# A change to a kernel

A Trainium2 kernel in raw Bass. Each change is traced through the code before it is run; then its result is given, and at the end why.

## The inputs

From the reference program:

~~~python
D_MODEL = 1024
BATCH = 1
SEQ = 1024
DEPTH = 2
DEC_BATCH = 8
DEC_SEQ = 8
PAST_LEN = 512
PAGE_SIZE = 128
N_MIXERS = 2
N_GDN = (DEPTH + 1) // 2
N_NSA = DEPTH // 2
GDN_HEADS = 8
GDN_DK = 128
GDN_DV = 128
GDN_CONV = 4
GDN_CHUNK = 64
GDN_QKV = GDN_HEADS * (2 * GDN_DK + GDN_DV)
GDN_IN = GDN_QKV + GDN_HEADS * GDN_DV + 2 * GDN_HEADS
NSA_HEADS = 16
NSA_KV_GROUPS = 2
NSA_HPG = NSA_HEADS // NSA_KV_GROUPS
NSA_DH = 64
NSA_KV_DIM = NSA_KV_GROUPS * NSA_DH
CMP_LEN = 32
CMP_STRIDE = 16
CMP_HID = 256
SEL_BLOCK = 64
SEL_TOP = 16
WINDOW = 512
Q_BLOCK = 128
NSA_IN = NSA_HEADS * NSA_DH + 6 * NSA_KV_DIM + 3 * NSA_HEADS
D_FF = ((-(-8 * D_MODEL // 3) + 255) // 256) * 256
RMS_EPS = 1e-6
L2_EPS = 1e-6
NEG_BIG = -1e30
kernel_name = 'hybrid_gdn_nsa_decoder_step'
~~~

The reference program's inputs, by name, type and shape:

~~~text
x_prompt: float32 [1, 1024, 1024]
x_sample: float32 [8, 8, 1024]
cache_nsa_kv: float32 [1, 40, 128, 4, 2, 64]
cache_nsa_win: float32 [1, 8, 512, 2, 2, 64]
state_gdn: float32 [1, 8, 8, 128, 128]
state_gdn_conv: float32 [1, 8, 3, 3072]
page_table: int32 [8, 4]
norm1_w: float32 [2, 1024]
norm2_w: float32 [2, 1024]
final_norm_w: float32 [1024]
gdn_w_in: float32 [1, 1024, 4112]
gdn_conv_w: float32 [1, 4, 3072]
gdn_A_log: float32 [1, 8]
gdn_dt_bias: float32 [1, 8]
gdn_norm_w: float32 [1, 128]
gdn_w_out: float32 [1, 1024, 1024]
nsa_w_in: float32 [1, 1024, 1840]
nsa_pe_k: float32 [1, 32, 64]
nsa_pe_v: float32 [1, 32, 64]
nsa_cmp_w1_k: float32 [1, 2048, 256]
nsa_cmp_w2_k: float32 [1, 256, 64]
nsa_cmp_w1_v: float32 [1, 2048, 256]
nsa_cmp_w2_v: float32 [1, 256, 64]
nsa_w_out: float32 [1, 1024, 1024]
ffn_w_in: float32 [2, 1024, 5632]
ffn_w_out: float32 [2, 2816, 1024]
~~~

## The kernel

This version passes the check below. Parts that the changes do not touch are left out, as marked.

~~~python
from contextlib import ExitStack
import numpy as np
import concourse.bass as bass
from concourse import mybir
F32 = mybir.dt.float32
I32 = mybir.dt.int32
ALU = mybir.AluOpType
ACT = mybir.ActivationFunctionType
AX = mybir.AxisListType
ds = bass.ds
P = 128
D = 1024
KD = D // P
TP = 1024
NB, TS = 8, 8
NS = NB * TS
NT = TP + NS
# ... lines 18 to 21 left out
DFF = 2816
KF = DFF // P
NH = 16
DH = 64
NPG = 4
NPHYS = 40
NCMP = 63
# ... lines 29 to 76 left out
def open_core(nc, ctx, io):
# ... lines 78 to 82 left out
    def sb(name, cols):
        return ctx.enter_context(nc.sbuf_tensor(name, [P, cols], F32))
# ... lines 85 to 87 left out
    c.xTf = c.xT.rearrange("p k t -> p (k t)")
# ... lines 89 to 91 left out
    c.W = 32900
# ... lines 93 to 100 left out
    c.at = 0
# ... lines 102 to 106 left out
def take(c, cols):
    a = c.work[:, c.at:c.at + cols]
    c.at += cols
    assert c.at <= c.W, c.at
    return a
# ... lines 112 to 124 left out
def sems(nc, ctx, c, *names):
    c.n += 1
    new = [nc.alloc_semaphore(f"{n}_{c.n}") for n in names]
    c.open_sems += new
    return new
# ... lines 130 to 134 left out
def load_stage(c):
    nc, io = c.nc, c.io
    c.at = 0
# ... lines 138 to 140 left out
    with ExitStack() as ctx:
        ld, ldc, tr, ev, zero, cpy = sems(nc, ctx, c, "loaded", "consts_loaded", "turned", "evacuated", "zeroed", "zero2")
        with nc.Block() as block:
# ... lines 144 to 164 left out
            def _(pe):
                pe.wait_ge(ldc, 16)
                pe.wait_ge(ld, 9 * 16)
                for n, (src, dst) in enumerate(jobs):
# ... lines 169 to 171 left out
                    pe.transpose(bank(c, n % 8)[:, 0:r], src, const(c, "ident")[0:r, 0:r]).then_inc(tr, 1)
            @block.vector
            def _(dve):
                for n, (src, dst) in enumerate(jobs):
                    dve.wait_ge(tr, n + 1)
                    w = dst.shape[1]
                    dve.tensor_copy(dst, bank(c, n % 8)[:, 0:w]).then_inc(ev, 1)
def norm_stage(c, which, out, base):
    nc = c.nc
    c.at = base
    sq = take(c, 2 * NT).rearrange("p (s t) -> p s t", s=2)
    rt = take(c, NT)
    with ExitStack() as ctx:
        sqr, ss, root, inv, done = sems(nc, ctx, c, "squared", "summed", "rooted", "inverted", "normed")
        acc = proj_psum(c, 0)
        with nc.Block() as block:
            @block.scalar
            def _(act):
                for k in range(KD):
                    if k >= 2:
                        act.wait_ge(ss, k - 1)
                    act.activation(sq[:, k % 2, :], c.xT[:, k, :], ACT.Square).then_inc(sqr, 1)
                act.wait_ge(ss, KD)
                for (o, w), a in zip(CH, acc):
                    act.activation(rt[:, o:o + w], a, ACT.Sqrt, bias=const(c, "eps"), scale=1.0 / D).then_inc(root, 1)
# ... lines 197 to 204 left out
            def _(dve):
                dve.wait_ge(root, 3)
                dve.reciprocal(rt[:, :], rt[:, :]).then_inc(inv, 1)
                dve.wait_ge(inv, 1)
                for k in range(KD):
                    dve.scalar_tensor_tensor(out=out[:, k, :], in0=c.xT[:, k, :], scalar=c.normw[:, which * 8 + k:which * 8 + k + 1],
                                             in1=rt[:, :], op0=ALU.mult, op1=ALU.mult).then_inc(done, 1)
def mm_tile(pe, dst, w, rhs, nk):
    for (o, n), a in zip(CH, dst):
        for k in range(nk):
            mm = pe.matmul(a, w[:, k, :], rhs[:, k, o:o + n], start=(k == 0), stop=(k == nk - 1))
    return mm
class Norm:
    def __init__(self, which, ssq, sq):
# ... lines 219 to 227 stand in the diff
                                    in1=p.sq[:, o:o + HT], op0=ALU.mult, op1=ALU.mult)
def square_sum(c, pe, p, half, b):
    for n in range(2):
        o = half * HT + n * SUB
        pe.matmul(bank(c, b + n)[:, 0:SUB], const(c, "ones"), p.ssq[:, o:o + SUB], start=True, stop=False)
        mm = pe.matmul(bank(c, b + n)[:, 0:SUB], const(c, "ones"), p.sq[:, o:o + SUB], start=False, stop=True)
    return mm
def root_of(c, act, p, half, b):
    o = half * HT
    return act.activation(p.sq[:, o:o + HT].rearrange("p (n t) -> p n t", n=2), bank(c, b, 2).rearrange("p (n t) -> p n t", n=2)[:, :, 0:SUB],
# ... lines 238 to 253 stand in the diff
                pe.wait_ge(normed, k + 1)
# ... lines 255 to 267 stand in the diff
            return b[0], b[4], b[3], b[2], b[1], b[5]
        return b[0], b[1], b[2], b[3], b[4], b[5]
    def load(self, sp, src, n, role):
        sem = (self.gl, self.ul, self.uh, self.gh)[role]
# ... lines 272 to 284 stand in the diff
        return bank(c, 4 * (n % 2) + a)[:, 0:SUB]
    def tokens(n, half):
        o = (n // PAIRS) * HT + half * SUB
        return slice(o, o + SUB)
    def x(n, row, half):
        return c.xT[:, 2 * (n % PAIRS) + row, tokens(n, half)]
# ... lines 291 to 313 stand in the diff
                    sp.wait_ge(s4, n)
# ... lines 315 to 322 stand in the diff
                    for k in range(hk):
                        mm = pe.matmul(acc(n, a), w[:, k, :], t[:, k, :], start=(first and k == 0), stop=(k == hk - 1), skip_group_check=True)
                    mm.then_inc(pd, 1)
                def step(n):
                    gl, ul, uh, gh, w1, w2 = ow.roles(n)
                    b11, b21, b22 = rhs[:, lo, tokens(n, 0)], rhs[:, hi, tokens(n, 0)], rhs[:, hi, tokens(n, 1)]
                    def product1():
                        pe.wait_ge(ow.gl, 16 * npc * (n + 1))
                        if n >= 2:
                            pe.wait_ge(x11, n - 1)
                        product(n, 0, gl, b11, True)
                    def product2():
                        pe.wait_ge(s2, n + 1)
                        pe.wait_ge(t2, n + 1)
                        if n >= 2:
                            pe.wait_ge(u2, n - 1)
                        product(n, 1, w2, ty, True)
                    def product4():
                        pe.wait_ge(s1, n + 1)
                        pe.wait_ge(t1, n + 1)
                        if n >= 2:
                            pe.wait_ge(x12, n - 1)
                        product(n, 3, w1, tx, True)
                    def product5():
                        pe.wait_ge(ow.gh, 16 * npc * (n + 1))
                        pe.wait_ge(cp, n + 1)
                        product(n, 0, gh, b21, False)
                    def product3():
                        pe.wait_ge(s3, n + 1)
# ... lines 352 to 358 stand in the diff
                        product(n, 3, w2, b22, False)
                    def product6():
                        pe.wait_ge(ow.uh, 16 * npc * (n + 1))
                        pe.wait_ge(t4, n + 1)
                        pe.wait_ge(x22b, n + 1)
                        product(n, 2, uh, ty, False)
                    product1()
                    if n == 0:
                        product5()
                    product2()
                    product4()
                    if n:
                        product5()
                    if n == PAIRS + 1:
                        pe.wait_ge(added, added_by(PAIRS - 1, 2))
                        pe.wait_ge(sqd, 4 * PAIRS)
                        pe.wait_ge(x11, n)
                        pe.wait_ge(u2, n)
                        square_sum(c, pe, p, 0, 0).then_inc(summed, 1)
# ... lines 378 to 380 left out
                for n in range(STEPS):
                    if n == PAIRS + 2:
                        pe.wait_ge(root, 1)
                    step(n)
            @block.vector
            def _(dve):
                def mix1(n):
                    dve.tensor_tensor(tx, rhs[:, lo, tokens(n, 1)], rhs[:, lo, tokens(n, 0)], ALU.subtract).then_inc(t1, 1)
                def mix2(n):
                    dve.wait_ge(t1, n + 1)
                    dve.tensor_tensor(ty, rhs[:, hi, tokens(n, 1)], tx, ALU.subtract).then_inc(t2, 1)
                def weights_of_first():
                    gl, ul, uh, gh, w1, w2 = ow.roles(0)
                    dve.wait_ge(ow.ul, 16 * npc)
                    dve.wait_ge(ow.uh, 16 * npc)
                    dve.tensor_tensor(w1, ul, uh, ALU.add).then_inc(s1, 1)
                    dve.wait_ge(ow.gl, 16 * npc)
                    dve.wait_ge(s1, 1)
                    dve.tensor_tensor(ul, gl, ul, ALU.subtract).then_inc(s3, 1)
# ... lines 400 to 443 stand in the diff
                    act.wait_ge(pd, done(n, 1))
                    if n:
                        act.wait_ge(pa, 3 * n)
                    act.activation(pu, acc(n, 0), ACT.Copy).then_inc(cp, 1)
                    pr = n % PAIRS
# ... lines 449 to 455 stand in the diff
                        root_of(c, act, p, 0, 0).then_inc(root, 1)
                    act.wait_ge(x12, n + 1)
                    act.wait_ge(added, added_by(n, 2) + 1)
                    act.activation(p.sq[:, tokens(n, 1)], x(n, 0, 1), ACT.Square).then_inc(sqd, 1)
                    act.wait_ge(x21, n + 1)
                    act.activation(p.sq[:, tokens(n, 0)], x(n, 1, 0), ACT.Square).then_inc(sqd, 1)
            @block.gpsimd
            def _(pool):
                def add_squares(n, which):
                    pool.wait_ge(sqd, 4 * n + which)
# ... lines 466 to 501 stand in the diff
    f = Nsa()
    f.hid = take(c, KF * NT)
    f.wb, f.s1, f.s2, f.s4, slots = [], [], [], [], []
    for j in range(2):
        slots.append(c.at)
        f.wb += [take(c, KD * P).rearrange("p (k f) -> p k f", k=KD) for _ in range(2)]
        for s in (f.s1, f.s2, f.s4):
            s.append(take(c, HK * P).rearrange("p (k f) -> p k f", k=HK))
    top = c.at
    f.p1, f.u2, f.u3 = [[take(c, SUB) for _ in range(2)] for _ in range(3)]
    f.sg = c.work[:, top:top + NT]
    HKF = KF // 2
    W = HKF * P
    o = slots[0]
    c.at = o + 2 * W + HKF * SUB
# ... lines 517 to 522 stand in the diff
def ffn_first_weights(c, layer):
    f = ffn_buffers(c)
    sem = sems(c.nc, None, c, *[f"{a}{j}" for a in ("gate_w_loaded", "up_w_loaded") for j in range(2)])
    c.in_flight = sem
    w_in = c.io["ffn_w_in"][layer].rearrange("(k p) f -> p k f", p=P)
    def issue(sp):
        for j in range(2):
            sp.dma_start(f.wb[2 * j], w_in[:, :, j * P:(j + 1) * P]).then_inc(sem[j], 16)
            sp.dma_start(f.wb[2 * j + 1], w_in[:, :, DFF + j * P:DFF + (j + 1) * P]).then_inc(sem[2 + j], 16)
    return sem, issue
def ffn_stages(c, layer, pre, before, which, after):
# ... lines 534 to 536 left out
    hid3 = hid.rearrange("p (k t) -> p k t", k=KF)
    w_in = io["ffn_w_in"][layer].rearrange("(k p) f -> p k f", p=P)
    w_out = io["ffn_w_out"][layer].rearrange("(k p) f -> p k f", p=P)
    park = nc.dram_tensor(f"ffn_parked_residual{layer}", (P, KD * NT), F32).ap()
    t1, t2, t3, t4 = [c.xTf[:, n * HK * HT:(n + 1) * HK * HT].rearrange("p (k t) -> p k t", k=HK) for n in range(4)]
    lo, hi = slice(0, HK), slice(HK, KD)
    b11, b12, b21, b22 = c.xn[:, lo, 0:HT], c.xn[:, lo, HT:NT], c.xn[:, hi, 0:HT], c.xn[:, hi, HT:NT]
    PAIRS = KF - 1
    assert PAIRS % 2 == 1
    def acc(a, n):
# ... lines 547 to 560 stand in the diff
            @block.sync
            def _(sp):
                sp.dma_start(park, c.xTf).then_inc(parked, 16)
                def reload(n, j):
                    sp.dma_start(wb[2 * j], w_in[:, :, ds(n * P + 2 * P, P)]).then_inc(gw[j], 16)
                    sp.dma_start(wb[2 * j + 1], w_in[:, :, ds(n * P + (2 * P + DFF), P)]).then_inc(uw[j], 16)
                sp.wait_ge(umm, 1)
                reload(0, 0)
                with sp.Fori(0, (PAIRS - 3) // 2) as i:
                    for j in range(2):
                        sp.wait_ge(mm, i * 28 + (14 * j + 14))
                        reload(i * 2 + (j + 1), (j + 1) % 2)
                sp.wait_ge(mm, 14 * (PAIRS - 2))
                reload(PAIRS - 2, 1)
                sp.wait_ge(mm, 14 * (PAIRS - 1))
                for role in (0, 3):
                    ow.load(sp, out_w, 0, role)
# ... lines 578 to 585 stand in the diff
                pe.wait_ge(uw[0], 16)
                mm_first(c, pe, before, [(proj_psum(c, 0), wb[0], gmm), (proj_psum(c, 1), wb[1], umm)], normed, summed)
                def product(a, n, w, t, first):
                    for k in range(HK):
                        ins = pe.matmul(acc(a, n), w[:, k, :], t[:, k, a * SUB:(a + 1) * SUB], start=(first and k == 0), stop=(k == HK - 1),
                                        skip_group_check=True)
                    ins.then_inc(mm, 1)
                def pair(n, slot):
                    g, u = wb[2 * slot], wb[2 * slot + 1]
                    pe.wait_ge(wmix, n * 4 + 4)
                    for a in range(2):
                        pe.wait_ge(av, n * 6 + (3 * a + 2))
                        pe.wait_ge(dv, n * 10 + (5 * a + 5))
                        product(a, 0, g[:, lo, :], b11, True)
                        product(a, 1, f.s2[slot], t2, True)
# ... lines 601 to 609 left out
                pe.wait_ge(silu, 2)
                pe.wait_ge(prod, 2)
# ... lines 612 to 616 left out
            def _(act):
                act.sem_inc(av, 6)
                act.wait_ge(summed, 1)
                root_of(c, act, before, 1, 6).then_inc(root, 1)
                act.wait_ge(gmm, 1)
                for o, n, a in proj_parts(c, 0):
                    act.activation(like(sg[:, o:o + n], a), a, ACT.Silu).then_inc(silu, 1)
                act.wait_ge(prod, 2)
                def part(n, a):
                    act.wait_ge(mm, n * 14 + (7 * a + 1))
                    act.wait_ge(pv, n * 4 + (2 * a + 1))
                    act.activation(f.p1[a], acc(a, 0), ACT.Copy).then_inc(av, 1)
                    act.wait_ge(mm, n * 14 + (7 * a + 5))
                    act.wait_ge(dv, n * 10 + (5 * a + 11))
                    act.activation(f.p1[a], acc(a, 0), ACT.Silu).then_inc(av, 1)
# ... lines 632 to 640 left out
            def _(dve):
# ... lines 642 to 653 left out
                for o, n, a in proj_parts(c, 3):
                    dve.tensor_tensor(like(hid[:, o:o + n], a), like(sg[:, o:o + n], a), a, ALU.mult).then_inc(prod, 1)
                def part(n, a):
                    dve.wait_ge(mm, n * 14 + (7 * a + 2))
                    dve.wait_ge(av, n * 6 + (3 * a + 7))
                    dve.tensor_tensor(f.u2[a], f.p1[a], acc(a, 1), ALU.add).then_inc(dv, 1)
# ... lines 660 to 662 left out
                    dve.tensor_tensor(f.u3[a], f.u2[a], acc(a, 2), ALU.add).then_inc(dv, 1)
                    dve.wait_ge(mm, n * 14 + (7 * a + 4))
                    dve.wait_ge(dv, n * 10 + (5 * a + 12))
                    dve.tensor_tensor(f.u3[a], f.u3[a], acc(a, 3), ALU.add).then_inc(dv, 1)
                    dve.wait_ge(mm, n * 14 + (7 * a + 6))
                    dve.tensor_tensor(hid_at(n, 0, a), f.u2[a], acc(a, 2), ALU.add).then_inc(dv, 1)
                    dve.wait_ge(mm, n * 14 + (7 * a + 7))
                    dve.tensor_tensor(hid_at(n, 1, a), f.u2[a], acc(a, 3), ALU.add).then_inc(dv, 1)
# ... lines 671 to 677 left out
            def _(pool):
                pool.sem_inc(pv, 4)
                def mix(n, slot, seen):
# ... lines 681 to 683 left out
                    pool.tensor_tensor(f.s1[slot], u[:, lo, :], u[:, hi, :], ALU.add).then_inc(wmix, 1)
                    pool.wait_ge(wmix, n * 4 + 1)
                    pool.tensor_tensor(f.s2[slot], f.s1[slot], g[:, lo, :], ALU.subtract).then_inc(wmix, 1)
                    pool.tensor_tensor(u[:, lo, :], g[:, lo, :], u[:, lo, :], ALU.subtract).then_inc(wmix, 1)
                    pool.wait_ge(wmix, n * 4 + 2)
                    pool.tensor_tensor(f.s4[slot], g[:, hi, :], f.s2[slot], ALU.subtract).then_inc(wmix, 1)
# ... lines 690 to 696 left out
                with pool.Fori(0, (PAIRS - 1) // 2) as i:
                    mix(i * 2 + 1, 0, i * 16 + 32)
                    for a in range(2):
                        part(i * 2, a)
                    mix(i * 2 + 2, 1, i * 16 + 32)
                    for a in range(2):
                        part(i * 2 + 1, a)
# ... lines 704 to 710 stand in the diff
def gate_stage(c):
    nc, io = c.nc, c.io
    c.at = 0
    wba = take(c, KD * 16).rearrange("p (k f) -> p k f", k=KD)
    row = take(c, 16)
    ba = take(c, 144)
    t1, t2, t3 = take(c, 72), take(c, 72), take(c, 72)
# ... lines 718 to 726 left out
    with ExitStack() as ctx:
        ld, z, pm, step, a1, pg, rt, rk, rst = sems(nc, ctx, c, "gate_inputs", "zeroed", "products", "vector_step", "scalar_step", "sums",
                                                    "rows_turned", "rows_kept", "rows_stored")
        with nc.Block() as block:
            @block.sync
            def _(sp):
                sp.dma_start(wba, io["gdn_w_in"][0].rearrange("(k p) f -> p k f", p=P)[:, :, 4096:4112]).then_inc(ld, 16)
                sp.dma_start(row[0:1, 0:8], io["gdn_dt_bias"]).then_inc(ld, 16)
                sp.dma_start(row[0:1, 8:16], io["gdn_A_log"]).then_inc(ld, 16)
# ... lines 736 to 745 left out
            def _(pe):
# ... lines 747 to 752 left out
                pe.matmul(bank(c, 1)[:, 0:16], const(c, "ones")[0:1, :], row[0:1, :], start=True, stop=True).then_inc(pm, 1)
# ... lines 754 to 818 left out
STEPS = [("p1", 0), ("p1", 1), ("p2", 0), ("p2", 1)]
# ... lines 820 to 841 left out
def step_of(count):
    done = 0
# ... lines 844 to 848 left out
class Turn:
    def __init__(self, parts, more):
        self.left = sorted(parts, key=lambda e: e[0]) if more else []
# ... lines 852 to 854 left out
class Group:
    def __init__(self, n, r, o, c0, up, banks):
        self.n, self.r, self.o, self.c0, self.up = n, r, o, c0, up
        self.X, self.Y, self.Z = [512 * b for b in banks]
def gdn_stage(c):
    nc, io = c.nc, c.io
    c.at = 0
# ... lines 862 to 875 left out
    park = nc.dram_tensor("parked_residual", (P, KD * NT), F32).ap()
# ... lines 877 to 909 left out
    with ExitStack() as ctx:
        names = ["parked", "states_loaded", "states_stored", "state_out", "rows_loaded"] + [f"w{j}_loaded" for j in range(2)]
        (parked, s0l, sns, sto, gl, *wl) = sems(nc, ctx, c, *names)
        (made, taken, hist, conv, sil, sqd, rooted, nconv, kq, vz, vt) = sems(
            nc, ctx, c, "unit_projected", "unit_taken", "history_set", "conv_done", "activated", "squared",
            "root_ready", "conv_rows_kept", "key_query_ready", "gate_ready", "values_ready")
# ... lines 916 to 920 left out
        (s1, sa1, sbv, s2, sltr, sx, sxrd, spr, spsr, syr, sxr, smlr, sscaled) = sems(
            nc, ctx, c, "s_turned", "s_tail_keys", "s_values", "s_products", "s_l_ready", "s_scores", "s_x_begun", "s_p_product",
            "s_p_copied", "s_y_product", "s_x_updated", "s_l_masked", "s_keys_scaled")
        (ksr, rr, ur, usr, dsr, str_) = sems(nc, ctx, c, "key_state", "rhs_ready", "u_product", "u_copied", "state_product", "state_ready")
        (kss, kstc, kst2, rs, u2, us2, um2, o2, oc2, sn2) = sems(
            nc, ctx, c, "s_key_state", "s_copied", "s_turned_back", "s_rhs", "s_u", "s_u_copied", "s_u_spread", "s_out", "s_decay", "s_states")
        (oc, osq, oss, ort, yd, dc, pc, first_step) = sems(
            nc, ctx, c, "o_copied", "o_squared", "o_summed", "o_rooted", "y_done", "vector_chain", "params_copied", "first_conv_chain")
        with nc.Block() as block:
# ... lines 930 to 1165 left out
            def _(act):
                act.wait_ge(parked, 16)
                act.sem_inc(ort, 1)
                def take_unit(n, j, m, peeled):
# ... lines 1170 to 1172 left out
                    acc = unit_acc(u, m)
# ... lines 1174 to 1188 left out
                def silu(n, j):
# ... lines 1190 to 1211 left out
                def root(n, j):
# ... lines 1213 to 1296 left out
            def _(dve):
# ... lines 1298 to 1321 left out
                def normed(n, j):
# ... lines 1323 to 1467 left out
            def _(pool):
                pool.wait_ge(parked, 16)
# ... lines 1470 to 1504 left out
                    turn.before("o2")
                for j in range(3):
                    conv_edges(0, j, True)
                with pool.Fori(0, HG - 1) as i:
                    head(i, True)
                head(HG - 1, False)
# ... lines 1511 to 1518 stand in the diff
    with ExitStack() as ctx:
        back0, back1, tr, ev, st_ = sems(nc, ctx, c, "first_residual_back", "residual_back", "turned", "evacuated", "conv_stored")
        with nc.Block() as block:
            @block.sync
            def _(sp):
                for role in (0, 3, 1, 2):
                    ow.load(sp, out_w, 0, role)
                sp.dma_start(c.xTf[:, 0:2 * NT], park[:, 0:2 * NT]).then_inc(back0, 16)
                sp.dma_start(c.xTf[:, 2 * NT:], park[:, 2 * NT:]).then_inc(back1, 16)
# ... lines 1528 to 1542 left out
    def after(sp):
        sp.wait_ge(st_, 32)
        issue(sp)
    out_stage(c, ow, out_w, 1, yT.rearrange("p (k t) -> p k t", k=HG), (0, 1, 2, 3), p, after, (back0, back1))
    return p, pre
def final_stage(c, before):
    nc, io = c.nc, c.io
    c.at = 0
    rows = take(c, 9 * D).rearrange("p (t d) -> p t d", t=9)
    jobs = [(t, k) for t in range(9) for k in range(KD)]
    with ExitStack() as ctx:
        tr, ev, st_, normed, summed, root, inv = sems(nc, ctx, c, "turned", "evacuated", "rows_stored", "normed", "squares_summed", "rooted",
                                                      "inverted")
        with nc.Block() as block:
            @block.tensor
            def _(pe):
                square_sum(c, pe, before, 1, 6).then_inc(summed, 1)
                for n, (t, k) in enumerate(jobs):
# ... lines 1561 to 1563 left out
                    if t * P + r > HT:
                        pe.wait_ge(normed, k + 1)
# ... lines 1566 to 1589 left out
    c.at = 0
# ... lines 1591 to 1603 left out
def nsa_weights(c):
    f = ffn_buffers(c)
    tiles = f.hid.rearrange("p (k t) -> p k t", k=KF)[:, KF - KD:KF]
# ... lines 1607 to 1610 left out
def nsa_first_weights(c):
    wb, wg = nsa_weights(c)
    sem = sems(c.nc, None, c, "query_w0_loaded", "query_w1_loaded", "gate_w_loaded")
# ... lines 1614 to 1620 left out
def nsa_project(c, a, pre, before):
# ... lines 1622 to 1628 left out
    with ExitStack() as ctx:
        mm0, mm1, free0, free1, kw0, kw1, normed, summed, root, inv = sems(
# ... lines 1631 to 1680 left out
    park = nc.dram_tensor("decode_gates", (NS, 48), F32).ap()
# ... lines 1682 to 1734 left out
def compress_stage(c, a):
    nc, io = c.nc, c.io
    c.at = a.free
    NPAIR = TP // 2 + NB * PAST // 2
    NW = NPAIR // 8
    LJ = 16
# ... lines 1741 to 1744 left out
    w2 = take(c, 4 * DH).rearrange("p (k n f) -> p k n f", k=2, n=2)
# ... lines 1746 to 1748 left out
    w1 = c.xnf[:, 4096:8192].rearrange("p (j f) -> p j f", j=LJ)
# ... lines 1750 to 1896 left out
def prompt_attention(c, a):
    nc = c.nc
    c.at = a.free
    QT = TP // P
# ... lines 1901 to 1970 left out
    with ExitStack() as ctx:
# ... lines 1972 to 1976 left out
        with nc.Block() as block:
            @block.tensor
            def _(pe):
# ... lines 1980 to 2026 left out
                def turns_of(k):
# ... lines 2028 to 2035 left out
                    for x, gr in enumerate(groups(k)):
                        if order[k, x] >= 3:
                            group_kept(*by_order[order[k, x] - 3])
                        for m, (n, g) in enumerate(gr):
                            src = pc[:, n, :] if kind == "c" else buf(k, g)[:, n * P:(n + 1) * P]
# ... lines 2041 to 2070 left out
            def _(dve):
# ... lines 2072 to 2079 left out
                def maxima(k):
                    t, kind, i = steps[k]
                    for g in range(2):
                        dve.wait_ge(sc[g], k + 1)
                        if kind == "c":
                            s3 = scores_at(k, g)[:, 0:QT * NCMP].rearrange("p (i n) -> p i n", i=QT)
# ... lines 2086 to 2199 left out
def sample_attention(c, a):
# ... lines 2201 to 2205 left out
    c.at = a.free
# ... lines 2207 to 2222 left out
    with ExitStack() as ctx:
# ... lines 2224 to 2228 left out
        with nc.Block() as block:
# ... lines 2230 to 2326 left out
            def _(dve):
# ... lines 2328 to 2344 left out
                def keep(b, x):
# ... lines 2346 to 2349 left out
                    lo = 0
                    while lo < len(ws):
                        hi = lo
# ... lines 2353 to 2355 left out
                        lo = hi
# ... lines 2357 to 2363 left out
                def combine(b):
                    n = b % 2
                    o = ob[n]
                    acc = bank(c, 7)
# ... lines 2368 to 2400 left out
            def _(act):
# ... lines 2402 to 2416 left out
                def keep_last(b):
# ... lines 2418 to 2420 left out
                    for m, (_, _, _, w) in enumerate(GR[2]):
# ... lines 2422 to 2429 left out
                    if b + 1 < NB:
                        exps(b + 1)
def nsa_layer(c, pre, before):
    a = nsa_buffers(c)
    nsa_project(c, a, pre, before)
    compress_stage(c, a)
# ... lines 2436 to 2443 stand in the diff
                 w_out[g * 512 + half * 256:g * 512 + (half + 1) * 256, m * P:(m + 1) * P].rearrange("(h d) f -> d h f", d=DH)) for g in range(2)]
    nxt, issue = ffn_first_weights(c, 1)
    out_stage(c, ow, out_w, 2, c.xn, (), p, issue)
    return p, nxt
def hybrid_decoder_kernel(nc, io):
    with ExitStack() as ctx:
# ... lines 2450 to 2485 left out
~~~

## The check

Each version is built for the chip and then run in the instruction-level simulator with its race detector on. The run must end, and the outputs must be finite and agree with the reference within bounds. A version can fail by a data race, a semaphore race, a deadlock, NaN or inf, wrong values, a read of memory that it has not written, or a refusal by the build. The simulator fills memory that was never written with NaN and refuses most reads of bytes that still belong to an earlier tile.

## Change 1, to the kernel above

~~~diff
--- before.py
+++ after.py
@@ -219,9 +219,9 @@
         self.which, self.ssq, self.sq = which, ssq, sq
 HT = NT // 2
 SUB = HT // 2
-def inverse(c, dve, p, half):
-    o = half * HT
-    return dve.reciprocal(p.sq[:, o:o + HT], p.sq[:, o:o + HT])
+def inverse(c, dve, p, half, quarter):
+    o = half * HT + quarter * SUB
+    return dve.reciprocal(p.sq[:, o:o + SUB], p.sq[:, o:o + SUB])
 def normalise(c, dve, p, half, k):
     o = half * HT
     return dve.scalar_tensor_tensor(out=c.xn[:, k, o:o + HT], in0=c.xT[:, k, o:o + HT], scalar=c.normw[:, p.which * 8 + k:p.which * 8 + k + 1],
@@ -238,16 +238,18 @@
                           ACT.Sqrt, bias=const(c, "eps"), scale=1.0 / D)
 def second_half(c, dve, p, root, inv, normed):
     dve.wait_ge(root, 1)
-    inverse(c, dve, p, 1).then_inc(inv, 1)
-    dve.wait_ge(inv, 1)
+    for n in range(2):
+        inverse(c, dve, p, 1, n).then_inc(inv, 1)
+    dve.wait_ge(inv, 2)
     for k in range(KD):
         normalise(c, dve, p, 1, k).then_inc(normed, 1)
 def mm_first(c, pe, p, tiles, normed, summed):
-    for dst, w, done in tiles:
+    for m, (dst, w, done) in enumerate(tiles):
+        if m:
+            square_sum(c, pe, p, 1, 6).then_inc(summed, 1)
         o, n = CH[0]
         for k in range(KD):
             pe.matmul(dst[0], w[:, k, :], c.xn[:, k, o:o + n], start=(k == 0), stop=(k == KD - 1))
-    square_sum(c, pe, p, 1, 6).then_inc(summed, 1)
     for dst, w, done in tiles:
         for (o, n), a in zip(CH[1:], dst[1:]):
             for k in range(KD):
@@ -255,13 +257,16 @@
                 mm = pe.matmul(a, w[:, k, :], c.xn[:, k, o:o + n], start=(k == 0), stop=(k == KD - 1))
         mm.then_inc(done, 1)
 class OutWeights:
-    def __init__(self, c, hk, bufs, tx, ty, pu):
+    def __init__(self, c, hk, bufs, tx, ty, tz, pu):
         self.hk, self.pu = hk, pu
+        self.sets = len(bufs) == 12
         self.b = [a.rearrange("p (k f) -> p k f", k=hk) for a in bufs]
-        self.tx, self.ty = [a.rearrange("p (k t) -> p k t", k=hk) for a in (tx, ty)]
+        self.tx, self.ty, self.tz = [a.rearrange("p (k t) -> p k t", k=hk) for a in (tx, ty, tz)]
         self.gl, self.ul, self.uh, self.gh = sems(c.nc, None, c, "row1_lo_loaded", "row2_lo_loaded", "row2_hi_loaded", "row1_hi_loaded")
     def roles(self, n):
         b = self.b
+        if self.sets:
+            return b[6 * (n % 2):6 * (n % 2) + 6]
         if n == 0:
             return b[5], b[1], b[2], b[3], b[4], b[5]
         if n % 2:
@@ -272,13 +277,13 @@
         m, half = 2 * (n % 4) + (role in (1, 2)), role in (2, 3)
         for d, a in src(m, half, self.roles(n)[role]):
             sp.dma_start(d, a).then_inc(sem, 16)
-def out_stage(c, ow, src, npc, rhs, loaded, p, after=None, back=None):
+def out_stage(c, ow, src, npc, rhs, loaded, p, after=None, back=(), first_back=None, late_back=None):
     nc = c.nc
     hk = ow.hk
     STEPS, PAIRS = 8, 4
     FIRST, LATER = (1, 5, 2, 4, 3, 7, 6), (1, 2, 4, 5, 3, 7, 6)
     lo, hi = slice(0, hk), slice(hk, 2 * hk)
-    pu, tx, ty = ow.pu, ow.tx, ow.ty
+    pu, tx, ty, tz = ow.pu, ow.tx, ow.ty, ow.tz
     def done(n, product):
         return 7 * n + (LATER if n else FIRST).index(product) + 1
     def acc(n, a):
@@ -291,23 +296,29 @@
     def added_by(n, which):
         return sum(2 if m % PAIRS == PAIRS - 1 else 4 for m in range(n)) + which
     with ExitStack() as ctx:
-        pd, cp, u2, x11, x22a, x22b, x12, x21, t1, t2, t3, t4, s1, s2, s3, s4, pa, sqd, added, summed, root, inv, nrm = sems(
+        pd, cp, u2, x11, x22a, x22b, x12, x21, t1, t2, t3, t4, s1, s2, s3, s4, pa, sqd, added, summed, root, inv = sems(
             nc, ctx, c, "product_done", "product1_copied", "sum2_ready", "row11_done", "row22_part", "row22_done", "row12_done", "row21_done",
             "tokens1_mixed", "tokens2_mixed", "tokens3_mixed", "tokens4_mixed", "weights1_mixed", "weights2_mixed", "weights3_mixed",
-            "weights4_mixed", "sum2_added", "rows_squared", "squares_added", "squares_summed", "rooted", "inverted", "normed")
+            "weights4_mixed", "sum2_added", "rows_squared", "squares_added", "squares_summed", "rooted", "inverted")
         with nc.Block() as block:
             @block.sync
             def _(sp):
                 for role in range(4):
                     if role not in loaded:
                         ow.load(sp, src, 0, role)
-                for n in range(1, STEPS):
+                if first_back:
+                    first_back(sp)
+                def others(n):
+                    if n == 1 and late_back:
+                        sp.wait_ge(pd, done(0, 3))
+                        late_back(sp)
+                    if n == PAIRS + 1 and after:
+                        after(sp)
+                def load_in_turn(n):
                     sp.wait_ge(pd, done(n - 1, 1))
-                    if n > 1:
-                        sp.wait_ge(s2, n)
-                        sp.wait_ge(s3, n)
+                    sp.wait_ge(s2, n)
+                    sp.wait_ge(s3, n)
                     ow.load(sp, src, n, 0)
-                    sp.wait_ge(s2, n)
                     sp.wait_ge(pd, done(n - 1, 4))
                     ow.load(sp, src, n, 1)
                     sp.wait_ge(pd, done(n - 1, 5))
@@ -315,8 +326,18 @@
                     ow.load(sp, src, n, 2)
                     sp.wait_ge(pd, done(n - 1, 6))
                     ow.load(sp, src, n, 3)
-                    if n == PAIRS + 1 and after:
-                        after(sp)
+                def load_set(n):
+                    if n >= 2:
+                        sp.wait_ge(pd, 7 * (n - 1))
+                        sp.wait_ge(s4, n - 1)
+                    for role in (1, 2, 0, 3):
+                        ow.load(sp, src, n, role)
+                for n in range(1, STEPS):
+                    if ow.sets:
+                        load_set(n)
+                    else:
+                        load_in_turn(n)
+                    others(n)
             @block.tensor
             def _(pe):
                 def product(n, a, w, t, first):
@@ -352,7 +373,7 @@
                         pe.wait_ge(t3, n + 1)
                         if n >= 2:
                             pe.wait_ge(x21, n - 1)
-                        product(n, 2, ul, tx, True)
+                        product(n, 2, ul, tx if n else tz, True)
                     def product7():
                         pe.wait_ge(s4, n + 1)
                         pe.wait_ge(x22a, n + 1)
@@ -400,44 +421,62 @@
                     dve.wait_ge(pd, done(0, 1))
                     dve.wait_ge(s3, 1)
                     dve.tensor_tensor(w2, w1, gl, ALU.subtract).then_inc(s2, 1)
+                def mix3(n):
+                    dve.tensor_tensor(tx if n else tz, rhs[:, hi, tokens(n, 1)], rhs[:, lo, tokens(n, 1)], ALU.subtract).then_inc(t3, 1)
+                def normalise_some(ks):
+                    for k in ks:
+                        normalise(c, dve, p, 0, k)
                 mix1(0)
                 mix2(0)
                 weights_of_first()
+                mix3(0)
                 for n in range(STEPS):
+                    last = n == STEPS - 1
                     dve.wait_ge(cp, n + 1)
                     dve.wait_ge(pd, done(n, 2))
                     dve.tensor_tensor(pu, pu, acc(n, 1), ALU.add).then_inc(u2, 1)
                     dve.wait_ge(t2, n + 1)
                     dve.tensor_tensor(ty, rhs[:, hi, tokens(n, 0)], ty, ALU.subtract).then_inc(t4, 1)
+                    if last:
+                        dve.wait_ge(inv, 2)
+                        if ow.sets:
+                            normalise_some((0, 1))
                     dve.wait_ge(pd, done(n, 4))
-                    dve.wait_ge(pa, 3 * n + 1)
+                    if n:
+                        mix3(n)
+                    if n < len(back):
+                        dve.wait_ge(back[n], 16)
                     dve.tensor_tensor(x(n, 1, 1), x(n, 1, 1), acc(n, 3), ALU.add).then_inc(x22a, 1)
-                    dve.tensor_tensor(tx, rhs[:, hi, tokens(n, 1)], rhs[:, lo, tokens(n, 1)], ALU.subtract).then_inc(t3, 1)
+                    if last and ow.sets:
+                        normalise_some((2, 3))
                     dve.wait_ge(pd, done(n, 5))
                     dve.tensor_tensor(x(n, 0, 0), x(n, 0, 0), acc(n, 0), ALU.add).then_inc(x11, 1)
                     if n == STEPS - 2:
-                        dve.wait_ge(root, 1)
-                        inverse(c, dve, p, 0).then_inc(inv, 1)
+                        inverse(c, dve, p, 0, 1).then_inc(inv, 1)
+                    if last and ow.sets:
+                        normalise_some((4, 5))
                     dve.wait_ge(pd, done(n, 3))
                     dve.wait_ge(x22a, n + 1)
                     dve.tensor_tensor(x(n, 1, 1), x(n, 1, 1), acc(n, 2), ALU.add).then_inc(x22b, 1)
                     if n + 1 < STEPS:
                         mix1(n + 1)
+                    elif ow.sets:
+                        normalise_some((6, 7))
                     else:
-                        dve.wait_ge(inv, 1)
-                        for k in range(KD // 2):
-                            normalise(c, dve, p, 0, k).then_inc(nrm, 1)
+                        normalise_some(range(5))
                     dve.wait_ge(pd, done(n, 7))
-                    dve.wait_ge(pa, 3 * n + 2)
+                    dve.wait_ge(pa, 3 * n + 1)
                     dve.tensor_tensor(x(n, 0, 1), x(n, 0, 1), acc(n, 3), ALU.add).then_inc(x12, 1)
-                    if n + 1 == STEPS:
-                        for k in range(KD // 2, KD):
-                            normalise(c, dve, p, 0, k).then_inc(nrm, 1)
+                    if n == PAIRS + 1:
+                        dve.wait_ge(root, 1)
+                        inverse(c, dve, p, 0, 0).then_inc(inv, 1)
+                    if last and not ow.sets:
+                        normalise_some(range(5, KD))
                     dve.wait_ge(pd, done(n, 6))
-                    dve.wait_ge(pa, 3 * n + 3)
-                    dve.tensor_tensor(x(n, 1, 0), x(n, 1, 0), acc(n, 2), ALU.add).then_inc(x21, 1)
                     if n + 1 < STEPS:
                         mix2(n + 1)
+                    dve.wait_ge(pa, 3 * n + 2)
+                    dve.tensor_tensor(x(n, 1, 0), x(n, 1, 0), acc(n, 2), ALU.add).then_inc(x21, 1)
             @block.scalar
             def _(act):
                 for n in range(STEPS):
@@ -449,7 +488,7 @@
                     act.wait_ge(x11, n + 1)
                     act.wait_ge(added, added_by(n, 0) + 1)
                     act.activation(p.sq[:, tokens(n, 0)], x(n, 0, 0), ACT.Square).then_inc(sqd, 1)
-                    act.wait_ge(x22b, n + 1)
+                    act.wait_ge(pa, 3 * n + 3)
                     act.activation(p.sq[:, tokens(n, 1)], x(n, 1, 1), ACT.Square).then_inc(sqd, 1)
                     if n == PAIRS + 1:
                         act.wait_ge(summed, 1)
@@ -466,36 +505,60 @@
                     t = tokens(n, which in (2, 3))
                     pool.wait_ge(added, added_by(n, which))
                     pool.tensor_tensor(p.ssq[:, t], p.ssq[:, t], p.sq[:, t], ALU.add).then_inc(added, 1)
-                pool.memset(p.ssq, 0.0).then_inc(added, 1)
-                for n in range(STEPS):
+                def add_sum2(n, row, half):
+                    pool.tensor_tensor(x(n, row, half), x(n, row, half), pu, ALU.add).then_inc(pa, 1)
+                def mix_s1(n):
                     gl, ul, uh, gh, w1, w2 = ow.roles(n)
-                    last_pair = n % PAIRS == PAIRS - 1
-                    if back is not None and n < 2:
-                        pool.wait_ge(back[n], 16)
-                    pool.wait_ge(u2, n + 1)
-                    for row, half in ((1, 1), (0, 1), (1, 0)):
-                        pool.tensor_tensor(x(n, row, half), x(n, row, half), pu, ALU.add).then_inc(pa, 1)
+                    if ow.sets:
+                        if n >= 2:
+                            pool.wait_ge(pd, 7 * (n - 1))
+                    else:
+                        pool.wait_ge(pd, done(n - 1, 3))
+                    pool.wait_ge(ow.ul, 16 * npc * (n + 1))
+                    pool.wait_ge(ow.uh, 16 * npc * (n + 1))
+                    pool.tensor_tensor(w1, ul, uh, ALU.add).then_inc(s1, 1)
+                def mix_s2(n):
+                    gl, ul, uh, gh, w1, w2 = ow.roles(n)
+                    pool.wait_ge(ow.gl, 16 * npc * (n + 1))
+                    if not ow.sets:
+                        pool.wait_ge(pd, done(n - 1, 7))
+                    pool.wait_ge(s1, n + 1)
+                    pool.tensor_tensor(w2, w1, gl, ALU.subtract).then_inc(s2, 1)
+                def mix_s3(n):
+                    gl, ul, uh, gh, w1, w2 = ow.roles(n)
+                    pool.wait_ge(s1, n + 1)
+                    pool.tensor_tensor(ul, gl, ul, ALU.subtract).then_inc(s3, 1)
+                def mix_s4(n):
+                    gl, ul, uh, gh, w1, w2 = ow.roles(n)
                     pool.wait_ge(ow.gh, 16 * npc * (n + 1))
                     pool.wait_ge(s2, n + 1)
                     pool.wait_ge(pd, done(n, 2))
                     pool.tensor_tensor(w2, gh, w2, ALU.subtract).then_inc(s4, 1)
+                pool.memset(p.ssq, 0.0).then_inc(added, 1)
+                for n in range(STEPS):
+                    if n < len(back):
+                        pool.wait_ge(back[n], 16)
+                    if n and not ow.sets:
+                        mix_s3(n)
+                    if n and n % PAIRS:
+                        add_squares(n - 1, 3)
+                        add_squares(n - 1, 4)
+                    mix_s4(n)
+                    pool.wait_ge(u2, n + 1)
+                    add_sum2(n, 0, 1)
+                    add_sum2(n, 1, 0)
+                    if ow.sets and n + 1 < STEPS:
+                        mix_s1(n + 1)
+                        mix_s2(n + 1)
+                        mix_s3(n + 1)
                     add_squares(n, 1)
-                    if n + 1 < STEPS:
-                        gl, ul, uh, gh, w1, w2 = ow.roles(n + 1)
-                        pool.wait_ge(pd, done(n, 3))
-                        pool.wait_ge(ow.ul, 16 * npc * (n + 2))
-                        pool.wait_ge(ow.uh, 16 * npc * (n + 2))
-                        pool.tensor_tensor(w1, ul, uh, ALU.add).then_inc(s1, 1)
+                    if not ow.sets and n + 1 < STEPS:
+                        mix_s1(n + 1)
+                    pool.wait_ge(x22b, n + 1)
+                    add_sum2(n, 1, 1)
                     add_squares(n, 2)
-                    if n + 1 < STEPS:
-                        pool.wait_ge(ow.gl, 16 * npc * (n + 2))
-                        pool.wait_ge(pd, done(n, 7))
-                        pool.wait_ge(s1, n + 2)
-                        pool.tensor_tensor(w2, w1, gl, ALU.subtract).then_inc(s2, 1)
-                        pool.tensor_tensor(ul, gl, ul, ALU.subtract).then_inc(s3, 1)
-                    if not last_pair:
-                        add_squares(n, 3)
-                        add_squares(n, 4)
+                    if not ow.sets and n + 1 < STEPS:
+                        mix_s2(n + 1)
 HK = KD // 2
 def ffn_buffers(c):
     c.at = 0
@@ -517,6 +580,7 @@
     f.spare = take(c, 592)
     f.ssq, f.sq, f.pu = take(c, NT), take(c, NT), take(c, SUB)
     f.tx, f.ty = c.xnf[:, 0:HKF * SUB], c.work[:, o + 2 * W:o + 2 * W + HKF * SUB]
+    f.tz = c.xTf[:, 5 * NT:5 * NT + HKF * SUB]
     xw = [c.xnf[:, HKF * SUB + n * W:HKF * SUB + (n + 1) * W] for n in range(4)]
     f.out_bufs = [xw[0], xw[1], xw[2], c.work[:, o:o + W], xw[3], c.work[:, o + W:o + 2 * W]]
     return f
@@ -547,14 +611,14 @@
         return bank(c, 4 * a + n)[:, 0:SUB]
     def hid_at(n, half, a):
         return hid[:, ds(n * NT + (half * HT + a * SUB + NT), SUB)]
-    ow = OutWeights(c, KF // 2, f.out_bufs, f.tx, f.ty, f.pu)
+    ow = OutWeights(c, KF // 2, f.out_bufs, f.tx, f.ty, f.tz, f.pu)
     def out_w(m, half, buf):
         return [(buf, w_out[:, half * (KF // 2):(half + 1) * (KF // 2), m * P:(m + 1) * P])]
     with ExitStack() as ctx:
         gw, uw = pre[0:2], pre[2:4]
-        gmm, umm, silu, prod, normed, summed, root, inv, parked, back0, back1 = sems(
+        gmm, umm, silu, prod, normed, summed, root, inv, parked, *back = sems(
             nc, ctx, c, "gate_done", "up_done", "silu_done", "hidden_done", "normed", "squares_summed",
-            "rooted", "inverted", "residual_parked", "first_residual_back", "residual_back")
+            "rooted", "inverted", "residual_parked", *[f"residual{n}_back" for n in range(3)])
         mixed, wmix, wstep, mm, av, dv, pv = sems(
             nc, ctx, c, "tokens_mixed", "weights_mixed", "weights_chain", "product_done", "scalar_done", "vector_done", "hidden_multiplied")
         with nc.Block() as block:
@@ -578,8 +642,6 @@
                 sp.wait_ge(mm, 14 * PAIRS)
                 for role in (1, 2):
                     ow.load(sp, out_w, 0, role)
-                sp.dma_start(c.xTf[:, 0:2 * NT], park[:, 0:2 * NT]).then_inc(back0, 16)
-                sp.dma_start(c.xTf[:, 2 * NT:], park[:, 2 * NT:]).then_inc(back1, 16)
             @block.tensor
             def _(pe):
                 pe.wait_ge(gw[0], 16)
@@ -704,7 +766,12 @@
                 for a in range(2):
                     part(PAIRS - 1, a)
     p = Norm(which, f.ssq, f.sq)
-    out_stage(c, ow, out_w, 1, hid3, (0, 1, 2, 3), p, after, (back0, back1))
+    def first_back(sp):
+        sp.dma_start(c.xTf[:, 0:2 * NT], park[:, 0:2 * NT]).then_inc(back[0], 16)
+        sp.dma_start(c.xTf[:, 2 * NT:5 * NT], park[:, 2 * NT:5 * NT]).then_inc(back[1], 16)
+    def late_back(sp):
+        sp.dma_start(c.xTf[:, 5 * NT:], park[:, 5 * NT:]).then_inc(back[2], 16)
+    out_stage(c, ow, out_w, 1, hid3, (0, 1, 2, 3), p, after, back, first_back, late_back)
     return p
 BETA, NBETA, GCUM, TAIL, ETOT, LOGA = range(6)
 NPAR = 6 * 9
@@ -1511,8 +1578,10 @@
     c.at = 0
     conv_rows = take(c, QKV)
     c.at = (HG + 6) * NT
-    ow = OutWeights(c, HK, [take(c, HK * P) for _ in range(6)], take(c, HK * SUB), take(c, HK * SUB), take(c, SUB))
+    bufs, pu = [take(c, HK * P) for _ in range(12)], take(c, SUB)
     p = Norm(2, take(c, NT), take(c, NT))
+    c.at = c.W - 3 * HK * SUB
+    ow = OutWeights(c, HK, bufs, take(c, HK * SUB), take(c, HK * SUB), take(c, HK * SUB), pu)
     w_out = io["gdn_w_out"][0].rearrange("(k p) f -> p k f", p=P)
     def out_w(m, half, buf):
         return [(buf, w_out[:, half * HK:(half + 1) * HK, m * P:(m + 1) * P])]
@@ -2436,8 +2505,10 @@
     prompt_attention(c, a)
     sample_attention(c, a)
     c.at = 12 * NT
-    ow = OutWeights(c, HK, [take(c, HK * P) for _ in range(6)], take(c, HK * SUB), take(c, HK * SUB), take(c, SUB))
+    bufs, pu = [take(c, HK * P) for _ in range(12)], take(c, SUB)
     p = Norm(3, take(c, NT), take(c, NT))
+    c.at = 0
+    ow = OutWeights(c, HK, bufs, take(c, HK * SUB), take(c, HK * SUB), take(c, HK * SUB), pu)
     w_out = c.io["nsa_w_out"][0]
     def out_w(m, half, buf):
         return [(buf[g * DH:(g + 1) * DH, :, :],
~~~

### Trace

**1. The diff, hunk by hunk.**
- `inverse` takes a quarter: 272 of 544 columns of `p.sq`.
- `second_half`: two inverses, then `inv` 2. `mm_first`: `square_sum` (banks 6, 7) moves between the tiles.
- `OutWeights`: `tz`; `sets` when there are 12 buffers; `roles` alternates between two groups of six.
- `out_stage` signature: `back` tuple, `first_back`, `late_back`; `nrm` dropped.
- Sync: `load_in_turn`, `load_set`, `others`, on `ow.gl/ul/uh/gh`.
- PE: product 3 of step 0 reads `tz`.
- Vector: `mix3`, `normalise_some`, order of `x22a`, `mix2`, the inverses and the `pa` waits.
- Scalar: the second square waits `pa` 3n+3.
- Pool: sums in order (0,1), (1,0), (1,1); mixes split; squares 3 and 4 deferred.
- FFN: `f.tz` in `xTf`, three `back` semaphores.
- GDN and NSA: 12 buffers; tx, ty, tz placed elsewhere.

**2. Inverse and square sum.** `second_half` covers columns 544..816 and 816..1088, then waits `inv` 2. In `out_stage` quarter 0 runs at n=5 after `root`, quarter 1 at n=6, and the last step waits `inv` 2 before it normalises. Scalar writes only the upper half of `p.sq` from n=4 on. The PSUM assignment in `proj_psum` is left out, so the moved banks 6 and 7 cannot be checked fully. `nrm` had no printed wait; no consumer is lost.

**3. FFN `tz`.** 5·1088 = 5440, plus 11·272 = 2992, ends at 8432, inside 8704. `first_back` writes 0..5440, which is disjoint. `late_back` overwrites `tz` and waits `pd` done(0,3), after product 3 has read it. Pair 0 uses rows 0-1 (`back[0]`), pair 1 rows 2-3 (`back[1]`), pair 2 rows 4-5 (`back[2]`); vector and pool both wait `back[n]` for n below 3. Pair 3 follows those. This closes at `if n < len(back)`.

**4. Tokens buffers.** `mix3(n)` overwrites tx after done(n,4), the reader being product 4. `mix1(n+1)` comes after done(n,3). `mix2(n+1)` overwrites ty after done(n,6). For n=0, `mix3(0)` writes `tz`, and product 3 reads `tx if n else tz`. The names agree on both engines, and `t3` still counts n+1.

**5. Sums into x.** Pool adds pu to (0,1), giving `pa` 3n+1, then (1,0), 3n+2. Vector waits those same values before `x12` and `x21`. For (1,1) pool waits `x22b` n+1, and scalar squares after 3n+3. Scalar rewrites pu only at `pa` 3n. These close.

**6. Squares counts.** The memset gives `added` 1. After pair 0's first two it is 3; pool adds 3 and 4 at the start of n=1, giving 5, and scalar at n=1 waits added_by(1,0)+1 = 5. At n=4 nothing is deferred: `n % PAIRS` is 0. PE at n=5 waits `added` 14 and `sqd` 16; square 15 itself waited `added` 15, so pair 3's second add is covered.

**7. Normalise over live buffers in the FFN.** Writes at k=0..4 reach xn columns up to 4896, which lie in tx (0..2992), xw0 (2992..4400) and xw1 (4400..5808). At n=7, gl is xw0, w1 is xw1, ul is xw3, gh is xw2. After done(7,3), products 1, 4 and 3 have finished, and product 3 waited `s3`. k=5..7 reach xw2 and xw3 only after done(7,7), which waited `s4`. In NSA `rhs` is `c.xn`, but n=7 reads columns 544..1087 while normalise writes 0..543.

**8. Space.** GDN: 14·1088 = 15232, +6144, +272, +2176 = 23824, below the FFN `hid` end 23936. FFN `wb` are 23936..25984 and 27520..29568. tx starts at 32900−3264 = 29636, above both, so `after` at n=5 does not land on it. NSA: 13056+6144+272+2176 = 21648; tx, ty, tz are 0..3264 and lie below. Whether hidden attention DMAs still touch 0..3264 is left out.

**9. Deadlock.** Pool at n=5 in the FFN waits done(5,3) and the loads of step 6. Those wait done(5,4), done(5,5), `s4` 6 and `s2`/`s3` 6, all earlier. Vector's `root` wait at n=5 comes after `x22b` and `x12`, while scalar needs `pa` 18 and PE's sum, which precedes product 3. With sets, `mix_s1(n+1)` waits pd 7n, all of step n−1. No cycle appears.

**10. Weight memory with two sets.** `load_set(2)` waits pd 7 and `s4` 1: PE and pool are finished with set 0. w1 and w2 are rewritten by pool after the same pd. The bytes are safe from overwriting.

**11. Do the load semaphores still identify their load?** The printed lines of `load_set`:
`if n >= 2: sp.wait_ge(pd, 7 * (n - 1))`
`for role in (1, 2, 0, 3): ow.load(sp, src, n, role)`
For n=1 there is no wait at all. In NSA `loaded` is `()`, npc is 2: sync issues eight DMAs for step 0, two per role semaphore, and at once eight more for step 1 on the same four semaphores. Then vector's `dve.wait_ge(ow.ul, 16 * npc)` wants 32, while 64 increments are in flight. Can 32 be reached by a mix? The Trainium skill's DMA page says completion is not FIFO per issuing engine, and that two DMAs in flight sharing one semaphore let the later one's early engine completions fill the count. Nothing between the loads orders them. The value can be met by step 1's increments while step 0's `ul` is incomplete.

**12. Do GDN and later steps share it?** In GDN set 0 is issued in the preceding block; no printed line waits those semaphores before `load_set(1)`, and vector waits `ow.ul` 16 only afterwards, though a hidden line of that block could. Step 2: load 2 is issued once pd is 7 and `s4` is 1, neither of which needs load 1 to have landed, while pool waits `ow.gl` 32·npc/2 for step 1. That is the same overlap again. The FFN path keeps one load per semaphore outstanding: `load_in_turn(n)` role 0 waits done(n−1,1), whose product waited `ow.gl` for n−1. The old code had this property everywhere. Double-buffered loads elsewhere use one semaphore per slot (`gw[j]`, `w{j}_loaded`).

**13. Weighing.** Mixes, counts, buffers and space hold. The one definite fault is the shared count of `ow.gl/ul/uh/gh` with two sets in flight. It exists on every schedule as a missing order, whatever the data turn out to be, so the expected report is a semaphore race on a weights-loaded wait in the first `out_stage` with sets. The resulting unordered weight read is the secondary reading. Some doubt remains over whether the detector orders DMAs on the same queue.

Verdict before the run: it fails with a semaphore race (chance of passing: 20 in 100).

### Result

The version failed with a semaphore race.

~~~text
SemaphoreRace: SP (I-3267) increments semaphore 195:row1_lo_loaded_16 from 16 to 32 and is not ordered after PE (I-3313)'s wait for it >= 16, which can be met by SP (I-3147) (incremented it to 16) and also by this update: on hardware the wait may pass after either.
~~~

## Trying a fix

Trace step 12 found this, in GDN: I-3147 is set 0's `gl` load, I-3267 load 1's, and I-3313 product 1's wait for 16. Step 11 covers NSA. Each load needs its semaphore's earlier count landed; waiting in `load_set` serves every role and both callers.

~~~diff
--- before.py
+++ after.py
@@ -332,4 +332,5 @@
                         sp.wait_ge(s4, n - 1)
                     for role in (1, 2, 0, 3):
+                        sp.wait_ge((ow.gl, ow.ul, ow.uh, ow.gh)[role], 16 * npc * n)
                         ow.load(sp, src, n, role)
                 for n in range(1, STEPS):
~~~

Load n now follows all 16 * npc * n earlier increments of its role's semaphore, so no wait for that count can be met by load n. Both buffer sets and early loading stay. Load n-1 is already issued and lands without help, so no cycle arises; no semaphore or space is added. The main risk is a hidden second fault, likely in buffer placement or reordered sums. Chance of passing: 79 in 100.

The patched version passed the check.

The pass bears out the cause and cures the fault; it was not run on a chip. "Each load needs its semaphore's earlier count landed" is too strong: a semaphore per set would also do. The line gives up having two sets' loads of one role in flight; `load_set` holds the only printed copy of the slip. Placement and reordered sums were not tested alone.

## Why change 1 failed

An increment that a wait does not count is safe once ordered after that wait or after the increments it counts; the message reports the first as missing, and the patch supplies the second. Before the change `sp.wait_ge(pd, done(n - 1, 1))` supplied the first for product 1's wait. A chip could read weights that have not landed, most plainly in NSA, where both sets were issued back to back (not run).

The trace in hindsight. Step 11 decided it, on the NSA case; step 12 extended it to GDN, where the reported wait sits.

Step 2 is false: "Scalar writes only the upper half of `p.sq` from n=4 on". At n=5 `root_of(c, act, p, 0, 0)` writes columns 0..543; the inverse waits `root`, so its closing holds.

Step 12 is false in "`ow.gl` 32·npc/2 for step 1": 16·npc·(1+1) is 32·npc.

The result settles step 12's doubt about a hidden wait and step 13's about DMAs on one queue: neither orders load 1 after PE's wait. Step 2's bank layout and step 8's attention DMAs rested on left-out lines; the patched version, which leaves both unchanged, drew no report there.

To carry over. When weight buffers are doubled so that a second load may be issued early, check that each load on a shared semaphore is ordered after every wait for the earlier load, or after that load has landed in full; otherwise give each slot its own semaphore and count.
